# A change to a kernel

A Trainium2 kernel in raw Bass. Each change is traced through the code before it is run; then its result is given, and at the end why.

## The inputs

From the reference program:

~~~python
D_MODEL = 1024
BATCH = 1
SEQ = 256
DEPTH = 2
CHUNK = 64
N_MIXERS = 2
LRU_WIDTH = D_MODEL
LRU_BLOCKS = 8
LRU_BLOCK = LRU_WIDTH // LRU_BLOCKS
CONV_WIDTH = 4
LRU_C = 8.0
FOX_HEADS = 16
FOX_HEAD_DIM = D_MODEL // FOX_HEADS
Q_BLOCK = 2 * CHUNK
D_FF = 7 * D_MODEL // 2
N_EXPERTS = 8
TOP_K = 2
RMS_EPS = 1e-6
N_LRU = (DEPTH + 1) // 2
N_FOX = DEPTH // 2
N_DENSE = (DEPTH + 1) // 2
N_MOE = DEPTH // 2
kernel_name = "hybrid_rglru_fox_moe_trunk"
_drawn_inputs = setup_inputs
def setup_inputs(seed: int = 0) -> dict:
    key = jax.random.key(seed)
    ks = jax.random.split(key, 24)
    f32 = jnp.float32
    nrm = lambda k, shape, s: jax.random.normal(k, shape, f32) * s
    D = D_MODEL
    u = jax.random.uniform(ks[8], (N_LRU, LRU_WIDTH), f32, minval=0.9, maxval=0.999)
    a0 = u ** (1.0 / LRU_C)
    log_lambda = jnp.log(a0) - jnp.log1p(-a0)
    return {
        "x": nrm(ks[0], (BATCH, SEQ, D), 1.0),
        "norm_mix": 1.0 + nrm(ks[1], (DEPTH, D), 0.01),
        "norm_ffn": 1.0 + nrm(ks[2], (DEPTH, D), 0.01),
        "lru_w_in": nrm(ks[3], (N_LRU, D, 2 * LRU_WIDTH), D ** -0.5),
        "lru_conv_w": nrm(ks[4], (N_LRU, CONV_WIDTH, LRU_WIDTH), CONV_WIDTH ** -0.5),
        "lru_conv_b": nrm(ks[5], (N_LRU, LRU_WIDTH), 0.01),
        "lru_w_a": nrm(ks[6], (N_LRU, LRU_BLOCKS, LRU_BLOCK, LRU_BLOCK), LRU_BLOCK ** -0.5),
        "lru_b_a": nrm(ks[7], (N_LRU, LRU_WIDTH), 0.01),
        "lru_w_x": nrm(ks[9], (N_LRU, LRU_BLOCKS, LRU_BLOCK, LRU_BLOCK), LRU_BLOCK ** -0.5),
        "lru_b_x": nrm(ks[10], (N_LRU, LRU_WIDTH), 0.01),
        "lru_log_lambda": log_lambda,
        "lru_w_out": nrm(ks[11], (N_LRU, LRU_WIDTH, D), LRU_WIDTH ** -0.5),
        "fox_w_in": nrm(ks[12], (N_FOX, D, 4 * D + FOX_HEADS), D ** -0.5),
        "fox_b_f": jax.random.uniform(ks[13], (N_FOX, FOX_HEADS), f32, minval=1.0, maxval=6.0),
        "fox_q_gain": 1.0 + nrm(ks[14], (N_FOX, FOX_HEAD_DIM), 0.01),
        "fox_k_gain": 1.0 + nrm(ks[15], (N_FOX, FOX_HEAD_DIM), 0.01),
        "fox_w_out": nrm(ks[16], (N_FOX, D, D), D ** -0.5),
        "ffn_w_gate": nrm(ks[17], (N_DENSE, D, D_FF), D ** -0.5),
        "ffn_w_up": nrm(ks[18], (N_DENSE, D, D_FF), D ** -0.5),
        "ffn_w_down": nrm(ks[19], (N_DENSE, D_FF, D), D_FF ** -0.5),
        "moe_router": nrm(ks[20], (N_MOE, D, N_EXPERTS), D ** -0.5),
        "moe_w_gate": nrm(ks[21], (N_MOE, N_EXPERTS, D, D_FF), D ** -0.5),
        "moe_w_up": nrm(ks[22], (N_MOE, N_EXPERTS, D, D_FF), D ** -0.5),
        "moe_w_down": nrm(ks[23], (N_MOE, N_EXPERTS, D_FF, D), D_FF ** -0.5),
    }
def setup_inputs(seed=0):
    import zlib
    import numpy as np
    out = dict(_drawn_inputs(seed))
    spreads = {}
    factors = {'lru_b_a': 8.0, 'lru_b_x': 4.031, 'fox_q_gain': 4.012, 'fox_k_gain': 4.042}
    for name, (base, spread) in spreads.items():
        noise = np.random.default_rng([zlib.crc32(name.encode()), seed]).standard_normal(out[name].shape)
        drawn = base * np.exp(spread * noise) if base else spread * noise
        out[name] = __import__('jax').numpy.asarray(drawn.astype(out[name].dtype))
    for name, factor in factors.items():
        out[name] = (out[name] * factor).astype(out[name].dtype)
    return out
~~~

## The kernel

This version passes the check below. Parts that the changes do not touch are left out, as marked.

~~~python
from contextlib import ExitStack
import concourse.bass as bass
from concourse import mybir
P = 128
D = 1024
KT = D // P
T = 256
TT = T // P
F = 3584
CW = 512
UK = 4
FC = F // CW
H = 16
HD = D // H
E = 8
CONV = 4
LRU_C = 8.0
EPS = 1e-6
NEG = -1e30
BIG = 3e38
HR = 4
LR = 3
RR = 6
FFN_UNITS = FC * 6
N_IN = 8
N_FFN = N_IN + 4
N_FOX = N_FFN + FFN_UNITS
N_FOXOUT = N_FOX + 16
N_MOE = N_FOXOUT + 4
PAIR_UNITS = 2 * FFN_UNITS
RING, SPLIT, RUN = 10, 3, 2
SKIP = 14
TURNS = (PAIR_UNITS + PAIR_UNITS // SKIP) // RING
assert TURNS * RING == PAIR_UNITS + PAIR_UNITS // SKIP and FFN_UNITS % SPLIT == 0
F32 = mybir.dt.float32
F32R = mybir.dt.float32r
I32 = mybir.dt.int32
ALU = mybir.AluOpType
ACT = mybir.ActivationFunctionType
AX_X = mybir.AxisListType.X
def base(c):
    return 0 if c == 0 else 4 + 6 * (c - 1)
def down(c):
    return base(c + 1) + 4 if c < FC - 1 else FFN_UNITS - 2
PAIRS = 4
PAIR_W = [2 * CW, 2 * CW, 2 * CW, CW]
PAIR_U = [w // CW * 2 for w in PAIR_W]
def turns(steps, jobs=(1, 0)):
    for b in range(0, len(steps), RUN):
        for job in jobs:
            for n in steps[b:b + RUN]:
                yield job, n
def pair_table(opening=False):
    units, place = [], {}
    def stage(kind, p, steps, jobs=(1, 0)):
        width = D if kind == "D" else PAIR_W[p]
        tiles = UK * CW // width
        row, col = (p * 2 * UK, 0) if kind == "D" else (0, p * 2 * CW)
        for job, n in turns(steps, jobs):
            place[kind, job, p, n] = len(units)
            units.append((job, "GUD".index(kind), row + n * tiles, col, width))
    for p in range(PAIRS):
        steps = range(PAIR_U[p])
        if p == 0 and opening:
            for kind, job, few in OPENING_STEPS:
                stage(kind, p, few, (job,))
            continue
        stage("G", p, steps)
        if p:
            stage("D", p - 1, range(0, 2))
        stage("U", p, steps)
        if p:
            stage("D", p - 1, range(2, PAIR_U[p - 1]))
    stage("D", PAIRS - 1, range(PAIR_U[PAIRS - 1]), (0, 1))
    assert len(units) == PAIR_UNITS == len(place)
    return units, place
OPENING_STEPS = (("G", 0, range(4)), ("G", 1, range(2)), ("U", 0, range(4)), ("G", 1, range(2, 4)),
                 ("U", 1, range(4)))
TABLE, PLACE = pair_table()
# ... lines 80 to 85 stand in the diff
def slot(i):
    return PLACES[(i + i // SKIP) % RING]
LANDED = [sum(slot(j) == slot(i) for j in range(i + 1)) for i in range(PAIR_UNITS)]
PER_SLOT = [sum(slot(i) == s for i in range(PAIR_UNITS)) for s in range(RING)]
def last_in_slot(i):
    return max(j for j in range(i - PAIR_UNITS, i) if slot(j % PAIR_UNITS) == slot(i))
class Group:
    def __init__(self, i, ahead=0, opening=False):
        self.i, self.ahead, self.m0 = i, ahead, N_MOE + ahead * PAIR_UNITS
        self.table, self.place, self.heavy = (TABLE_0, PLACE_0, HEAVY_0) if opening else (TABLE, PLACE, HEAVY)
    def units(self, n):
        return at(self.m0 + n, PAIR_UNITS, self.i)
    def nth(self, n, per=1):
        return at(per * self.ahead + n, per, self.i)
    def twice(self, n):
        return at(2 * self.ahead + n, 2, self.i)
    def col(self, later=0):
        return at(2 * (self.ahead + later), 2, self.i)
    def unit(self, kind, job, p, n):
        return self.place[kind, job, p, n % PAIR_U[p]]
    def landed(self, i):
        per = PER_SLOT[slot(i)]
        return at(16 * (LANDED[i] + self.ahead * per), 16 * per, self.i)
    def split(self, n):
        return at(N_MOE + self.ahead * FFN_UNITS + n, FFN_UNITS, self.i)
def freed(group, q):
    return (HEAVY[q - SPLIT] - PAIR_UNITS if q < SPLIT else group.heavy[q - SPLIT]) + 1
def last_dense(place):
    turn, of = (place, RR) if place < RR else (place - RR, LR) if place < RR + LR else (0, HR)
    return max(n for n in range(N_MOE) if n % of == turn)
HEAVY_DONE = PLACE["D", 0, PAIRS - 1, PAIR_U[PAIRS - 1] - 1] + 1
OPENING, SECOND = Group(0, 0, True), Group(0, 1)
AHEAD = [i for i in HEAVY_0 if i < RING]
BOTH = E // 2
LOOPS, LOOPS_MAX = BOTH - 3, E - 3
NC = 2 * E
def hybrid_trunk(nc, x, norm_mix, norm_ffn, lru_w_in, lru_conv_w, lru_conv_b, lru_w_a, lru_b_a, lru_w_x, lru_b_x,
                 lru_log_lambda, lru_w_out, fox_w_in, fox_b_f, fox_q_gain, fox_k_gain, fox_w_out, ffn_w_gate,
                 ffn_w_up, ffn_w_down, moe_router, moe_w_gate, moe_w_up, moe_w_down, out):
    with ExitStack() as ctx:
        def sem(name):
            return ctx.enter_context(nc.semaphore(name))
        def sb(name, shape, dt=F32, where=None):
            return (where or ctx).enter_context(nc.sbuf_tensor(name, shape, dt))
        ps = ctx.enter_context(nc.psum_tensor("ps", [P, 8, CW], F32))
        with ExitStack() as w3:
            ring = sb("ring", [P, RING, UK * CW], where=w3)
        with ExitStack() as w4:
            lows = sb("lows", [P, RING, UK * CW], F32R, where=w4)
        raw = sb("raw", [P, RR, UK * CW])
        wlo = sb("wlo", [P, LR, UK * CW], F32R)
        whi = sb("whi", [P, HR, UK * CW], F32R)
        X = sb("X", [P, TT, D])
        with ExitStack() as r3:
            rows3 = sb("rows3", [P, 3 * D], where=r3)
        with ExitStack() as l3:
            yl_hi, yl_lo = (sb(s, [P, CW], F32R, where=l3) for s in ("yl_hi", "yl_lo"))
            sb("yl_gap", [P, D], where=l3)
            xl = sb("xl", [P, KT, HD], where=l3)
        sb("rows3_home", [P, 3 * D])
        xn = rows3[:, 0:TT * D].rearrange("p (t d) -> p t d", t=TT)
        junk = rows3[:, TT * D:]
        hT_hi = sb("hT_hi", [P, KT, T], F32R)
        hT_lo = sb("hT_lo", [P, KT, T], F32R)
        ident = sb("ident", [P, P])
        ident_r = sb("ident_r", [P, P], F32R)
# ... lines 152 to 154 left out
        mask_r = sb("mask_r", [P, T], F32R)
        head_row = sb("head_row", [P, H], F32R)
# ... lines 157 to 173 left out
        nFT = sb("nFT", [P, T], F32R)
# ... lines 175 to 198 left out
        with ExitStack() as a3:
            oT_hi = sb("oT_hi", [P, KT, T], F32R, where=a3)
            oT_lo = sb("oT_lo", [P, KT, T], F32R, where=a3)
            qT = sb("qT", [P, KT, T], where=a3)
            kT = sb("kT", [P, KT, T], where=a3)
# ... lines 204 to 206 left out
        with ExitStack() as a4:
# ... lines 208 to 220 left out
            aTl = sb("aTl", [P, 2, 2 * UK, HD], where=a4)
# ... lines 222 to 238 left out
        def light_T_bank(p):
            return ps[:, 3, 0:PAIR_W[p] // 2].rearrange("p (a g s) -> p a g s", g=2, s=HD)
# ... lines 241 to 251 left out
        par_T, xn_T, gate_r, gate_i, f_mm, f_cum, f_T, qk_T, scored, probs_T, pv_done, o_T, routed, slotted = (
            sem(s) for s in ("par_T", "xn_T", "gate_r", "gate_i", "f_mm", "f_cum", "f_T", "qk_T", "scored",
# ... lines 254 to 278 left out
        def unit_of(w, rows, col):
            return w[rows * P:(rows + UK) * P, col * CW:(col + 1) * CW].rearrange("(k p) n -> p k n", p=P)
# ... lines 281 to 291 left out
        def front_units():
            for col in (2, 3, 0, 1):
                for rows in (0, UK):
                    yield lru_w_in[0], rows, col
            for rows in (0, UK):
                for col in (0, 1):
                    yield lru_w_out[0], rows, col
            yield from swiglu_units(ffn_w_gate[0], ffn_w_up[0], ffn_w_down[0])
            for col in (0, 1, 2, 3, 4, 6, 5, 7):
                for rows in (0, UK):
                    yield fox_w_in[0], rows, col
            for rows in (0, UK):
                for col in (0, 1):
                    yield fox_w_out[0], rows, col
# ... lines 306 to 314 left out
        def _(sp):
# ... lines 316 to 319 left out
            for n, (w, rows, col) in enumerate(front_units()):
# ... lines 321 to 324 left out
                sp.dma_start(raw[:, n % RR].rearrange("p (k n) -> p k n", k=UK), unit_of(w, rows, col)
# ... lines 326 to 329 left out
            def pair_loads(group):
                experts = [slice(FIRST, FIRST + 1) if group is OPENING else None, None]
                for i in range(PAIR_UNITS):
                    job = group.table[i][0]
                    if group is OPENING and i in AHEAD:
                        continue
# ... lines 336 to 338 left out
                    if group is not OPENING or last_in_slot(i) >= 0:
                        sp.wait_ge(used, group.units(last_in_slot(i) + 1))
# ... lines 341 to 349 left out
            for i in AHEAD:
# ... lines 351 to 355 left out
                load(OPENING, i, slice(FIRST, FIRST + 1))
# ... lines 357 to 373 left out
        def _(pool):
# ... lines 375 to 388 left out
            pool.memset(nFT[:].bitcast(F32), 0.0).then_inc(consts, 1)
# ... lines 390 to 398 left out
            for half in range(2):
                for i, g in enumerate((fox_q_gain, fox_k_gain)):
                    pool.dma_start(qkg[half * HD:(half + 1) * HD, i:i + 1], g.rearrange("a d -> d a")
# ... lines 402 to 404 left out
            for cc in range(4):
# ... lines 406 to 408 left out
                pool.tensor_tensor(ssq[:, 2].rearrange("p (t h) -> p t h", t=TT),
                                   ssq[:, 2].rearrange("p (t h) -> p t h", t=TT),
                                   rstd[:, 4:6].unsqueeze(2).to_broadcast([P, TT, 8]), ALU.mult).then_inc(pow_done, 1)
# ... lines 412 to 415 left out
        def _(act):
            nxt = [1]
            def hi_to(n, group=None):
# ... lines 419 to 427 left out
                while nxt[0] < FFN_UNITS and group.heavy[nxt[0]] <= n:
                    q, i = nxt[0], group.heavy[nxt[0]]
                    act.wait_ge(arrived[slot(i)], group.landed(i))
                    act.wait_ge(used, N_MOE if group is OPENING and q < SPLIT else group.units(freed(group, q)))
# ... lines 432 to 471 left out
            def gates(ch):
                for ready, done, dst, half, bank0 in ((gate_r, sig_r, rg, 0, 4), (gate_i, sig_i, gi, KT, 6)):
                    for i in range(4):
                        c = 4 * ch + i
                        act.wait_ge(ready, 2 * (c // 2) + 2)
                        nc.scalar.activation(dst[:, c], ps[:, bank0 + i // 2, (i % 2) * T:(i % 2 + 1) * T],
# ... lines 478 to 539 left out
            for cc in range(5):
# ... lines 541 to 554 left out
                if 1 <= cc <= 4:
                    q = cc - 1
                    dst = (qT if q < 2 else kT)[:, 4 * (q % 2):4 * (q % 2) + 4]
                    act.wait_ge(qk_T, q + 1)
                    act.wait_ge(qkg_done, 1)
                    nc.scalar.activation(dst.rearrange("p c t -> p (c t)"),
# ... lines 561 to 566 left out
                if cc == 2:
                    act.wait_ge(f_T, 1)
                    nc.scalar.activation(nFT[0:H, :], ps[0:H, 0, 0:T], ACT.Copy).then_inc(fT_hi_done, 1)
# ... lines 570 to 651 left out
            def gathered_hi(group):
                act.wait_ge(m_gat, group.nth(1, 2))
                nc.scalar.activation(xg_hi[:], pair_view()[:, :, 0:P], ACT.Copy)
                nc.scalar.activation(xl[:], pair_view()[:, :, P:P + HD], ACT.Copy).then_inc(m_xh, 1)
# ... lines 656 to 663 left out
            def silu(group, p):
                act.wait_ge(used, group.units(group.unit("G", 0, p, -1) + 1))
# ... lines 666 to 671 left out
            def light_silu(group, p):
                n = PAIR_W[p] // 2
                act.wait_ge(used, group.units(group.unit("G", 1, p, -1) + 1))
# ... lines 675 to 697 left out
            def pair(group, following):
# ... lines 699 to 701 left out
                else:
                    nxt[0] = 1
                    y_to_hi(0, group.units(HEAVY_DONE - PAIR_UNITS), group.nth(0))
                    hi_to(4, group)
                    y_to_hi(1, group.units(0), group.nth(0))
# ... lines 707 to 743 left out
            y_to_hi(0, last.units(HEAVY_DONE), last.nth(1))
            y_to_hi(1, last.units(PAIR_UNITS), last.nth(1))
        @block.tensor
        def _(pe):
            mm = nc.tensor.matmul
            def tokens_unit(m, b, src, k0, tiles, dst, first, last, steps=range(UK), between=None):
                pe.wait_ge(lo_done, at(m, FFN_UNITS, b))
                for k in steps:
                    for t in range(tiles):
                        hi, lo = src(k0 + k, t)
                        mm(dst(t), hi, whi[:, m % HR, k * CW:(k + 1) * CW], start=first and k == 0, stop=False)
                        mm(dst(t), hi, wlo[:, m % LR, k * CW:(k + 1) * CW], start=False, stop=False)
                        ins = mm(dst(t), lo, whi[:, m % HR, k * CW:(k + 1) * CW], start=False, stop=last and k == UK - 1)
# ... lines 757 to 760 left out
            def landed_unit(bank):
                pe.wait_ge(landed[0], 16)
                for c in range(4):
                    dst = ps[:, bank + c // 2, (c % 2) * T:(c % 2 + 1) * T]
                    for k in range(UK):
                        if c == 0:
                            pe.wait_ge(h_f_done, k + 1)
                        ins = mm(dst, raw[:, 0, k * CW + c * P:k * CW + (c + 1) * P], h_f[:, k],
                                 start=k == 0 and c % 2 == 0, stop=False, skip_group_check=True)
                ins.then_inc(used, 1)
            def weights_unit(m, bank, half, columns=range(4)):
                pe.wait_ge(lo_done, m)
                for c in columns:
                    dst = ps[:, bank + c // 2, (c % 2) * T:(c % 2 + 1) * T]
                    for k in range(UK):
                        kk = half * UK + k
                        wh, wl = (w[:, m % n, k * CW + c * P:k * CW + (c + 1) * P] for w, n in ((whi, HR), (wlo, LR)))
                        mm(dst, wh, hT_hi[:, kk], start=half == 0 and k == 0 and c % 2 == 0, stop=False,
                           skip_group_check=True)
                        mm(dst, wh, hT_lo[:, kk], start=False, stop=False, skip_group_check=True)
                        ins = mm(dst, wl, hT_hi[:, kk], start=False, stop=half == 1 and k == UK - 1,
                                 skip_group_check=True)
                if c == 3:
                    ins.then_inc(used, 1)
            def transposes(src, done, banks=(0, 1, 2, 3), k0=0):
                for n, bank in enumerate(banks):
# ... lines 787 to 803 left out
            for t, done in enumerate((xn_done, xn_act)):
# ... lines 805 to 810 left out
            def lru_gates(ch):
                for g, (bank0, done, read) in enumerate(((4, gate_r, sig_r), (6, gate_i, sig_i))):
                    for i in range(4):
# ... lines 814 to 818 left out
                        mm(ps[:, bank0 + i // 2, (i % 2) * T:(i % 2 + 1) * T], wax[:, g, c], xc[:, c],
                           start=i % 2 == 0, stop=True, skip_group_check=True).then_inc(done, 1)
# ... lines 821 to 863 left out
            stream_transposes(1, 1)
            ffn_half(N_FFN + 1, 2, 0)
            pe.wait_ge(h_lo, 16)
            ffn_half(N_FFN + 2, 0, 1)
            ffn_half(N_FFN + 3, 2, 1)
            for c in range(1, FC):
                n = N_FFN + base(c)
                pe.wait_ge(f_silu, 2 * c)
                ffn_half(n, 0, 0)
                if c == 1:
                    ffn_transposes(0)
                ffn_half(n + 1, 0, 1)
                pe.wait_ge(f_alo, c)
                for half in range(2):
                    ffn_half(n + 2 + half, 2, half)
                ffn_down(c - 1, 0)
                ffn_transposes(c)
                ffn_down(c - 1, 1)
            pe.wait_ge(f_alo, FC)
            ffn_down(FC - 1, 0)
            ffn_down(FC - 1, 1, (0, 1))
            stream_transposes(2, 0)
            ffn_down(FC - 1, 1, (2, 3))
            def qk_transposes(q):
                pe.wait_ge(qn_done, q + 1)
                src = xn[:, q % 2].rearrange("p (t n) -> p t n", t=TT)
                for c in range(4):
                    for t in range(TT):
                        ins = nc.tensor.transpose(ps[:, 2 * q + c // 2, (c % 2) * T + t * P:(c % 2) * T + (t + 1) * P],
                                                  src[:, t, c * P:(c + 1) * P], ident[:])
                ins.then_inc(qk_T, 1)
            def right_half(step):
                if step == UK - 1:
                    stream_transposes(2, 1)
            def forget_gates(step):
                for q in range(2 * step, 2 * step + 2):
                    t, k = q // KT, q % KT
                    for n, a in enumerate(of_hT(k, t)):
                        ins = mm(ps[:, 7, t * 2 * H:(t + 1) * 2 * H], a, wf2[:, k], start=q == 0 and n == 0,
                                 stop=k == KT - 1 and n == 1, skip_group_check=True)
                if step == 7:
                    ins.then_inc(f_mm, 1)
            for cc in range(5):
                if cc == 3:
                    pe.wait_ge(f_negF, 1)
                    pe.wait_ge(qk_done, 1)
                    for t in range(TT):
                        ins = nc.tensor.transpose(ps[0:H, 0, t * P:(t + 1) * P], nF[:, t], ident[:])
                    ins.then_inc(f_T, 1)
                if cc == 4:
                    pe.wait_ge(fT_lo_done, 1)
                for half in range(2):
                    if cc == 0:
                        pe.wait_ge(h_lo, 16 + 4 * half + 4)
                    if cc == 1 and half == 0:
                        pe.wait_ge(small_lo, 2)
                    tokens_unit(N_FOX + 2 * cc + half, None, of_hT, UK * half, TT,
                                lambda t: ps[:, 2 * (cc % 4) + t], half == 0, half == 1,
                                between={0: right_half, 1: forget_gates}.get(cc) if half == 0 else None)
                if cc == 2:
                    pe.wait_ge(f_log, 1)
                    mm(ps[:, 7, 64:64 + H], upper[:], fx[:, 7, 0], start=True, stop=True, skip_group_check=True)
                    mm(ps[:, 7, 64 + H:64 + 2 * H], ones[:], fx[:, 7, 0], start=False, stop=False, skip_group_check=True)
                    mm(ps[:, 7, 64 + H:64 + 2 * H], upper[:], fx[:, 7, 1], start=False, stop=True,
                       skip_group_check=True).then_inc(f_cum, 1)
# ... lines 929 to 958 stand in the diff
                    pe.wait_ge(exped, 8 * i + (4, 6, 8)[r % 3])
                    for a in range(4):
                        ins = nc.tensor.transpose(ps[:, 3 * (1 - i % 2) + r % 3, a * P:(a + 1) * P],
                                                  probs[i % 2][:, 4 * (r % 3) + a], ident[:])
                    ins.then_inc(probs_T, 1)
# ... lines 964 to 975 stand in the diff
                                 skip_group_check=True)
                    ins.then_inc(pv_done, 1)
            def fox_unit(n, *steps):
                tokens_unit(N_FOX + 10 + n, None, of_hT, UK * (n % 2), TT, lambda t: ps[:, 6 + t], n % 2 == 0,
                            n % 2 == 1, steps or range(UK))
            def gated(t, k):
                return sg[k // UK][:, t, (k % UK) * P:(k % UK + 1) * P]
            def out_unit(n, *steps):
                pe.wait_ge(o_lo, 2 * (n // 2) + 2)
                tokens_unit(N_FOXOUT + n, None,
                            lambda k, t: (oT_hi[:, k, t * P:(t + 1) * P], oT_lo[:, k, t * P:(t + 1) * P]),
                            UK * (n // 2), TT, lambda t: ps[:, X_BANKS[n % 2] + t], n // 2 == 0, n // 2 == 1,
# ... lines 988 to 1005 stand in the diff
            probs_transposes(2)
            fox_unit(1, 1)
            values(1)
            fox_unit(1, 2)
            values(2)
            probs_transposes(3)
            fox_unit(1, 3)
            probs_transposes(4)
            values(3)
            probs_transposes(5)
            pe.wait_ge(g_sig, 2)
            fox_unit(2, 0)
            values(4)
            fox_unit(2, 1)
            pe.wait_ge(o_done, 8)
# ... lines 1021 to 1038 stand in the diff
            values(6)
            fox_unit(4, 1)
            values(7)
            probs_transposes(9)
            fox_unit(4, 2)
            values(8)
            probs_transposes(10)
            fox_unit(4, 3)
            transposes(gated, o_T, O_BANKS[0:2], 0)
            values(9)
            fox_unit(5, 0)
            probs_transposes(11)
            fox_unit(5, 1)
            values(10)
            fox_unit(5, 2)
            values(11)
            fox_unit(5, 3)
            out_unit(0)
            out_unit(1, 0, 1)
            pe.wait_ge(o_done, 32)
            transposes(gated, o_T, O_BANKS[2:4], UK)
            out_unit(1, 2, 3)
            out_unit(2)
            def keep_busy(count):
                for n in range(count):
                    mm(ps[:, 4 + n % 2], ident_r[:], hT_hi[:, 0:2].rearrange("p k t -> p (k t)"), start=True,
                       stop=True)
            def router(ks):
                for k in ks:
                    pe.wait_ge(h_lo, 24 + k + 1)
                    for t in range(TT):
                        hi, lo = of_hT(k, t)
                        for n, a in enumerate((hi, lo)):
                            ins = mm(ps[:, 7, t * 2 * E:(t + 1) * 2 * E], a, rw2[:, k],
                                     start=t == 0 and k == 0 and n == 0, stop=k == KT - 1 and n == 1,
                                     skip_group_check=True)
                return ins
            out_unit(3, 0, 1)
            stream_transposes(3, 0)
            out_unit(3, 2, 3)
            router(LEFT)
            stream_transposes(3, 1)
            keep_busy(3)
            router(RIGHT).then_inc(routed, 1)
            keep_busy(8)
            pe.wait_ge(picked, 1)
            sel = tk[:, 9]
            mm(ps[:, 7, 64:64 + E], ones[:], sel[:, 0], start=True, stop=False, skip_group_check=True)
            mm(ps[:, 7, 64:64 + E], ones[:], sel[:, 1], start=False, stop=True,
               skip_group_check=True).then_inc(slotted, 1)
            mm(ps[:, 6, 32:32 + E], upper[:], sel[:, 0], start=True, stop=True, skip_group_check=True)
            mm(ps[:, 6, 40:40 + E], ones[:], sel[:, 0], start=False, stop=False, skip_group_check=True)
            mm(ps[:, 6, 40:40 + E], upper[:], sel[:, 1], start=False, stop=True,
               skip_group_check=True).then_inc(slotted, 1)
            keep_busy(10)
            def gather(group, part):
                pe.wait_ge(m_S, group.nth(1))
                h = (hn_hi, hn_lo)[part]
                bank = 0 if group is OPENING and part else 4
                for k in range(KT):
                    for t in range(TT):
                        ins = mm(ps[:, bank + k // 2, k % 2 * T:(k % 2 + 1) * T], h[:, t, k * P:(k + 1) * P], S[:, t],
                                 start=k % 2 == 0 and t == 0, stop=t == 1, skip_group_check=True)
                ins.then_inc(m_gat, 1)
            def scatter_one(bank, job, j, t):
                rows = slice(j * HD, (j + 1) * HD) if job else slice(0, P)
                cols = slice(0, CW) if job else slice(j * CW, (j + 1) * CW)
                for q, y in enumerate((y_hi[job], y_lo[job])):
                    ins = mm(ps[:, bank], ST[rows, job, t * P:(t + 1) * P], y[rows, cols], start=job == 0 and q == 0,
# ... lines 1108 to 1114 left out
            def selection_transposes(group):
                for job in range(2):
                    for t in range(TT):
                        mm(ps[:, 0, job * T + t * P:job * T + (t + 1) * P], S[:, t, job * P:(job + 1) * P],
                           ident_r[:], start=job == 0 and t == 0, stop=True, skip_group_check=True)
                for job in range(2):
                    for t in range(TT):
                        ins = mm(ps[:, 1, 2 * job:2 * job + 2], S[:, t, job * P:(job + 1) * P].bitcast(F32),
                                 cols[:, TT + t], start=job == 0 and t == 0, stop=t == 1, skip_group_check=True)
# ... lines 1124 to 1140 left out
            def heavy_unit(group, i, src, bank, first, last):
# ... lines 1142 to 1145 left out
                for k in range(tiles):
                    hi, lo = src(k)
                    for h in range(width // CW):
                        cols = slice(k * width + h * CW, k * width + (h + 1) * CW)
                        mm(ps[:, bank + h], hi, w_hi[:, cols], start=first and k == 0, stop=False)
                        mm(ps[:, bank + h], hi, w_lo[:, cols], start=False, stop=False)
                        ins = mm(ps[:, bank + h], lo, w_hi[:, cols], start=False, stop=last and k == tiles - 1)
                ins.then_inc(used, 1)
            def light_unit(group, i, src, bank, first, last):
# ... lines 1155 to 1158 left out
                for k in range(tiles):
                    for g in range(2):
                        cols = slice(k * width + g * half, k * width + (g + 1) * half)
                        ins = mm(ps[g * HD:(g + 1) * HD, bank, 0:half], src(k), ring[:, slot(i), cols],
                                 start=first and k == 0, stop=last and k == tiles - 1, skip_group_check=True)
# ... lines 1164 to 1254 left out
            for n in range(6):
                mm(ps[:, 4 + n % 2, 0:T], ident_r[:], mask_r[:], start=True, stop=True)
# ... lines 1257 to 1273 left out
        def _(dve):
# ... lines 1275 to 1382 left out
            def z_to_lo(g):
                cs = slice(4 * g, 4 * g + 4)
# ... lines 1385 to 1400 left out
            for g in range(2):
                cs = slice(4 * g, 4 * g + 4)
# ... lines 1403 to 1416 left out
            nc.vector.tensor_copy(ident_r[:], ident[:]).then_inc(const_r, 1)
            nc.vector.tensor_tensor(head_row[:], ident[:, 0:H], ident[:, 32:32 + H], ALU.add).then_inc(const_r, 1)
            nc.vector.tensor_copy(mask_r[:], mask[:]).then_inc(const_r, 1)
            nc.vector.tensor_copy(iota2[:].rearrange("p (q s) -> p q s", q=2),
                                  iota[:, 0:HD].unsqueeze(1).to_broadcast([P, 2, HD])).then_inc(const_r, 1)
            dve.wait_ge(small_in, 16 * 7)
            nc.vector.tensor_scalar(qkg[:, 0:1], qkg[:, 0:1], float(HD) ** -0.5, None, ALU.mult).then_inc(qkg_done, 1)
# ... lines 1424 to 1458 left out
            dve.wait_ge(used, N_FOX)
            add_to_x(6, 1)
            transposed_lo(2, RIGHT)
            stream_mean_squares(2, 0)
            stream_mean_squares(2, 1)
            dve.wait_ge(pow_done, 3)
            link(nc.vector.tensor_tensor(rms2, rstd[:, 4:6], rstd[:, 4:6], ALU.mult))
            link(nc.vector.tensor_scalar(rms2, rms2, 1.0 / HD, None, ALU.mult))
            for cc in range(5):
                m = N_FOX + 2 * cc + 1
                bank = 2 * (cc % 4)
                lo_to(m + 2)
                if cc < 4:
                    dve.wait_ge(squared, cc + 1)
                    nc.vector.tensor_reduce(ssq[:, 0], junk[:].rearrange("p (h d) -> p h d", d=HD), AX_X, ALU.add
                                            ).then_inc(ssq_done, 1)
                    dve.wait_ge(ssq_done, 2 * cc + 1)
                    for t in range(TT):
                        heads = slice(8 * t, 8 * t + 8)
                        ins = nc.vector.tensor_scalar(ssq[:, 1, heads], ssq[:, 0, heads], rms2[:, t:t + 1], EPS,
                                                      ALU.mult, ALU.add)
                    ins.then_inc(ssq_done, 1)
                if cc == 1:
                    dve.wait_ge(f_mm, 1)
                    for part in range(2):
                        for t in range(TT):
                            c0 = (2 * t + part) * H
                            ins = nc.vector.scalar_tensor_tensor(out=fx[:, 0, t], in0=ps[:, 7, c0:c0 + H],
                                                                 scalar=rstd[:, 4 + t:5 + t],
                                                                 in1=fx[:, 0, t] if part else bf[:], op0=ALU.mult,
                                                                 op1=ALU.add)
                        link(ins)
                    nc.vector.scalar_tensor_tensor(out=fx[:, 1], in0=fx[:, 0], scalar=-1.0, in1=fx[:, 0], op0=ALU.mult,
                                                   op1=ALU.min).then_inc(f_neg, 1)
                    dve.wait_ge(f_exp, 1)
                    half_log = log1p(fx[:, 2], (fx[:, 3], fx[:, 4], fx[:, 5]))
                    link(nc.vector.tensor_scalar(fx[:, 6], fx[:, 0], 0.0, None, ALU.min))
                    nc.vector.scalar_tensor_tensor(out=fx[:, 7], in0=half_log, scalar=-2.0, in1=fx[:, 6], op0=ALU.mult,
                                                   op1=ALU.add).then_inc(f_log, 1)
                elif cc < 4:
                    lo_to(m + 3)
                if cc < 4:
                    dve.wait_ge(pow_done, 3 + 2 * cc + 2)
                    nc.vector.tensor_tensor(xn[:, cc % 2].rearrange("p (h d) -> p h d", d=HD),
                                            ps[:, bank:bank + 2].rearrange("p b (h d) -> p (b h) d", d=HD),
                                            ssq[:, 2].unsqueeze(2).to_broadcast([P, TT * 8, HD]), ALU.mult
                                            ).then_inc(qn_done, 1)
                if cc == 1:
                    lo_to(m + 3)
                    dve.wait_ge(f_cum, 1)
                    nc.vector.tensor_scalar(nF[:].rearrange("p t h -> p (t h)"), ps[:, 7, 64:64 + 2 * H], -1.0, None,
                                            ALU.mult).then_inc(f_negF, 1)
                if cc == 2:
                    dve.wait_ge(fT_hi_done, 1)
                    nc.vector.tensor_tensor(nFT[32:32 + H, :], ps[0:H, 0, 0:T], nFT[0:H, :].bitcast(F32),
                                            ALU.subtract).then_inc(fT_lo_done, 1)
            def row_max_first(i):
                a = 3 * (1 - i % 2)
                dve.wait_ge(scored, 2 * i + 1)
                nc.vector.tensor_reduce(nm[:, i, 0:4], ps[:, a].rearrange("p (j k) -> p j k", k=P), AX_X, ALU.max,
                                        negate=True).then_inc(nmax, 1)
            def row_max_second(i):
                a = 3 * (1 - i % 2)
                dve.wait_ge(scored, 2 * i + 2)
                nc.vector.tensor_reduce(nm[:, i, 4:8],
# ... lines 1524 to 1537 stand in the diff
                                                       scalar=rinv[:, i, r:r + 1], in1=g, op0=ALU.mult,
                                                       op1=ALU.mult).then_inc(o_done, 1)
            def outputs_T_lo(*rounds):
                for r in rounds:
                    dve.wait_ge(o_hi, r + 1)
                    nc.vector.tensor_tensor(oT_lo[:, 2 * r:2 * r + 2].rearrange("p k t -> p (k t)"), ps[:, O_BANKS[r]],
                                            oT_hi[:, 2 * r:2 * r + 2].rearrange("p k t -> p (k t)").bitcast(F32),
                                            ALU.subtract).then_inc(o_lo, 1)
            row_max_first(0)
            row_max_second(0)
            row_max_first(1)
            lo_to(N_FOX + 13)
            row_max_second(1)
            lo_to(N_FOX + 14)
            outputs(0)
            row_max_first(2)
            outputs(1)
            lo_to(N_FOX + 15)
            row_max_second(2)
            row_max_first(3)
            row_max_second(3)
            lo_to(N_FOXOUT)
            outputs_T_lo(0, 1)
            lo_to(N_FOXOUT + 1)
            outputs(2)
            outputs(3)
            lo_to(N_FOXOUT + 3)
            outputs_T_lo(2, 3)
            def gained(j):
                cols = slice(j * CW, (j + 1) * CW)
                if j == 0:
                    dve.wait_ge(gb_in, 16)
                dve.wait_ge(x_done, 5 + j)
                nc.vector.tensor_tensor(xn[:, :, cols], X[:, :, cols], gb[:, cols].unsqueeze(1).to_broadcast([P, TT, CW]),
                                        ALU.mult).then_inc(hn_done, 1)
            for j in range(2):
                dve.wait_ge(used, N_FOXOUT + j + 3)
                add_to_x(X_BANKS[j], j)
                gained(j)
                if j == 0:
                    transposed_lo(3, LEFT)
                    stream_mean_squares(3, 0)
            rank = tk[:, 1]
            for t in range(TT):
                ins = nc.vector.tensor_scalar(rank[:, t], iota[:, 0:E], -1.0, float(E + 1), ALU.mult, ALU.add)
            link(ins)
            nc.vector.tensor_scalar(rank[:, 0, FIRST:FIRST + 1], rank[:, 0, FIRST:FIRST + 1], float(2 * E * T), None,
                                    ALU.add)
            link(nc.vector.tensor_tensor(order[:], iota[:, 0:E].unsqueeze(2).to_broadcast([P, E, E]),
                                         iota[:, 0:E].unsqueeze(1).to_broadcast([P, E, E]), ALU.is_gt))
            transposed_lo(3, RIGHT)
            stream_mean_squares(3, 1)
            def bc(a):
                return a.unsqueeze(2).to_broadcast([P, TT, E])
            dve.wait_ge(routed, 1)
            halves = ps[:, 7, 0:TT * 2 * E].rearrange("p (t h e) -> p t h e", t=TT, h=2)
            logits = tk[:, 0]
            link(nc.vector.tensor_copy(tk[:, 10], halves[:, :, 0]))
            link(nc.vector.tensor_tensor(logits, halves[:, :, 1], tk[:, 10], ALU.add))
            def theirs(a):
                return a.unsqueeze(2).to_broadcast([P, TT, E, E])
            def own(a):
                return a.unsqueeze(3).to_broadcast([P, TT, E, E])
            above, level = prod[:, 0:TT], prod[:, TT:2 * TT]
            nc.vector.tensor_tensor(level, theirs(logits), own(logits), ALU.is_equal)
            link(nc.vector.tensor_tensor(above, theirs(logits), own(logits), ALU.is_gt))
            link(nc.vector.tensor_tensor(level, level, order[:].unsqueeze(1).to_broadcast([P, TT, E, E]), ALU.mult))
# ... lines 1605 to 1612 left out
            def by_rank(rows):
                n = rows.stop - rows.start
                link(nc.vector.tensor_tensor(prod[:, rows], vals[:, rows].unsqueeze(2).to_broadcast([P, n, E, E]),
                                             order[:].unsqueeze(1).to_broadcast([P, n, E, E]), ALU.mult))
                link(nc.vector.tensor_reduce(ranked[:, rows].rearrange("p v r -> p (v r)"),
                                             prod[:, rows].rearrange("p v r e -> p (v r) e"), AX_X, ALU.add))
# ... lines 1619 to 1626 left out
            mark(nc.vector.tensor_tensor(order[:], srt[:, 0].unsqueeze(1).to_broadcast([P, E, E]),
                                         srt[:, 0].unsqueeze(2).to_broadcast([P, E, E]), ALU.is_ge))
# ... lines 1629 to 1632 left out
            link(nc.vector.tensor_tensor(order[:], srt[:, 1].unsqueeze(1).to_broadcast([P, E, E]),
                                         iota[:, 0:E].unsqueeze(2).to_broadcast([P, E, E]), ALU.is_equal))
            by_rank(slice(4, 5))
# ... lines 1636 to 1639 left out
            by_rank(slice(0, 2))
# ... lines 1641 to 1656 left out
            def expert_weights():
# ... lines 1658 to 1664 left out
                by_rank(slice(2, 4))
                nc.vector.tensor_copy(cols[:, TT:2 * TT], ranked[:, 2:4, 0:E:BOTH]).then_inc(m_col, 1)
            def expert_lists():
# ... lines 1668 to 1672 left out
                nc.vector.tensor_scalar(tab[:, 0:2, E + 1:NC:2], ranked[:, 0:2, BOTH:E], -float(HD), None, ALU.add)
                nc.vector.tensor_copy(in_pairs(ids[:, E:NC]), by_size(ranked[:, 4]))
                nc.vector.tensor_scalar(srt[:, 0], vals[:, 5], float(P) + 0.5, None, ALU.is_gt)
                link(nc.vector.tensor_scalar(srt[:, 1], vals[:, 5], float(HD) + 0.5, None, ALU.is_gt))
# ... lines 1677 to 1703 left out
            def product(group, p):
                n, bank = PAIR_W[p], 4
                dve.wait_ge(used, group.units(group.unit("U", 0, p, -1) + 1))
# ... lines 1707 to 1714 left out
            def light_product(group, p):
                n = PAIR_W[p] // 2
                dve.wait_ge(used, group.units(group.unit("U", 1, p, -1) + 1))
                dve.wait_ge(l_silu, group.nth(p + 1, PAIRS))
                nc.vector.tensor_tensor(gl[:, 0:n], gl[:, 0:n], ps[:, 7, 0:n], ALU.mult).then_inc(l_act, 1)
            def light_rows(group):
                bank = 0 if group is OPENING else 4
                dve.wait_ge(m_xl, group.nth(1))
                nc.vector.tensor_tensor(xl[:], ps[:, bank:bank + 4].rearrange("p b n -> p (b n)").rearrange(
                    "p (k c) -> p k c", c=2 * P)[:, :, P:P + HD], xl[:], ALU.add).then_inc(m_xs, 1)
# ... lines 1725 to 1796 left out
def kernel(**inputs):
# ... lines 1798 to 1803 left out
    for name in _INS:
        a = _np.ascontiguousarray(inputs[name])
        arrays[f"in_{name}_dram"] = a
        args.append(nc.dram_tensor(f"in_{name}_dram", a.shape, _mybir.dt.from_np(a.dtype), kind="ExternalInput").ap())
    for i, (shape, dtype) in enumerate(_OUTS):
        dt = _mybir.dt.from_np(_np.dtype(dtype))
        args.append(nc.dram_tensor(f"out_{i}_dram", shape, dt, kind="ExternalOutput").ap())
# ... lines 1811 to 1813 left out
~~~

## The check

Each version is built for the chip and then run in the instruction-level simulator with its race detector on. The run must end, and the outputs must be finite and agree with the reference within bounds. A version can fail by a data race, a semaphore race, a deadlock, NaN or inf, wrong values, a read of memory that it has not written, or a refusal by the build. The simulator fills memory that was never written with NaN and refuses most reads of bytes that still belong to an earlier tile. The race detector takes semaphore waits and drains, with what follows from them, as order. Queue order serves between TensorE's matmuls and transposes, except in the row-tile case below; on another engine it does not order a compute instruction's write after an earlier compute instruction's read, whatever the distance. It also counts as data races, when nothing orders them, two engines on one PSUM bank and 32-partition quadrant, reads included; two matmuls from different row tiles of one tiling mode into one bank and quadrant; and two Pool instructions in which different Q7 cores both read or both write the same 16 partitions, the cores being counted from each operand's start partition. A wait on an engine's compute instruction covers its earlier compute instructions. Most reads of SBUF or PSUM bytes last written under another tensor's name are refused, padding included.

## Change 1, to the kernel above

~~~diff
--- before.py
+++ after.py
@@ -80,6 +80,9 @@
 TABLE_0, PLACE_0 = pair_table(True)
 HEAVY, HEAVY_0 = ([i for i, unit in enumerate(table) if unit[0] == 0] for table in (TABLE, TABLE_0))
 FIRST = 1
+def head(i, qt, r):
+    c, p = (2 * i + r % 2, r // 2) if qt else (4 * (i // 2) + r, i % 2)
+    return 2 * c + p
 def at(count, per, i):
     return count if i is None else i * per + count
 PLACES = (2, 3, 4, 5, 9, 7, 0, 1, 8, 6)
@@ -929,30 +932,25 @@
                 if 1 <= cc <= 4:
                     qk_transposes(cc - 1)
             def scores(i, *parts):
-                s, p = i // 2, i % 2
-                rows = slice(p * HD, (p + 1) * HD)
-                for qt in range(TT):
-                    for part in range(1 + qt):
-                        if qt + part not in parts:
-                            continue
-                        bank = 3 * (1 - i % 2) + qt + part
-                        js = range(4) if qt == 0 else range(2 * part, 2 * part + 2)
-                        w = (qt + 1) * P
-                        for n, j in enumerate(js):
-                            h = 8 * s + 2 * j + p
-                            mm(ps[:, bank, n * w:(n + 1) * w], head_row[:, h:h + 1].to_broadcast([P, P]), nFT[:, 0:w],
-                               start=n == 0, stop=False, skip_group_check=True)
-                        mm(ps[:, bank].rearrange("p (j k) -> p j k", k=w)[:, :, w - P:w], ident_r[:],
-                           mask_r[:, P:T].unsqueeze(1).to_broadcast([P, CW // w, P]), start=False, stop=False,
-                           skip_group_check=True)
-                        for n, j in enumerate(js):
-                            c = 4 * s + j
-                            dst = ps[:, bank, n * w:(n + 1) * w]
-                            qs = slice(qt * P, (qt + 1) * P)
-                            ins = mm(dst, qT[rows, c, qs], kT[rows, c, 0:w], start=False, stop=True,
-                                     skip_group_check=True)
-                        if part == qt:
-                            ins.then_inc(scored, 1)
+                units = []
+                for part in parts:
+                    qt = int(part > 0)
+                    bank = 3 * (1 - i % 2) + part
+                    heads = range(4) if qt == 0 else range(2 * part - 2, 2 * part)
+                    w = (qt + 1) * P
+                    for n, r in enumerate(heads):
+                        h = head(i, qt, r)
+                        mm(ps[:, bank, n * w:(n + 1) * w], head_row[:, h:h + 1].to_broadcast([P, P]), nFT[:, 0:w],
+                           start=n == 0, stop=False, skip_group_check=True)
+                        units.append((n, h, qt, ps[:, bank, n * w:(n + 1) * w]))
+                    mm(ps[:, bank].rearrange("p (j k) -> p j k", k=w)[:, :, w - P:w], ident_r[:],
+                       mask_r[:, P:T].unsqueeze(1).to_broadcast([P, CW // w, P]), start=False, stop=False,
+                       skip_group_check=True)
+                for _, h, qt, dst in sorted(units, key=lambda u: u[0:2]):
+                    rows = slice(h % 2 * HD, (h % 2 + 1) * HD)
+                    ins = mm(dst, qT[rows, h // 2, qt * P:(qt + 1) * P], kT[rows, h // 2, 0:(qt + 1) * P], start=False,
+                             stop=True, skip_group_check=True)
+                ins.then_inc(scored, 1)
             def probs_transposes(*rounds):
                 for r in rounds:
                     i = r // 3
@@ -964,12 +962,12 @@
             def values(*rounds):
                 for r in rounds:
                     i = r // 3
-                    s, p, qt = i // 2, i % 2, int(r % 3 > 0)
+                    qt = int(r % 3 > 0)
                     pe.wait_ge(pT_done, r + 1)
                     for a in range(4):
                         j = a if qt == 0 else 2 * (r % 3 - 1) + a // 2
                         kt = 0 if qt == 0 else a % 2
-                        h = 8 * s + 2 * j + p
+                        h = head(i, qt, j)
                         vs = slice(h * HD, (h + 1) * HD)
                         dst = ps[:, 3 * (1 - i % 2), (4 * qt + j) * HD:(4 * qt + j + 1) * HD]
                         ins = mm(dst, pT[:, r % 2, a], V[:, kt, vs], start=r % 3 == 0 and a == 0, stop=kt == qt,
@@ -988,18 +986,17 @@
                             steps or range(UK))
             pe.wait_ge(qk_done, 3)
             pe.wait_ge(const_r, 3)
-            scores(0, 0, 1)
+            scores(0, 0)
             pe.wait_ge(qk_done, 4)
             fox_unit(0, 0)
-            scores(0, 2)
+            scores(0, 1, 2)
             fox_unit(0, 1)
             pe.wait_ge(v_done, 2)
             scores(1, 0)
             fox_unit(0, 2)
-            scores(1, 1)
             probs_transposes(0)
             fox_unit(0, 3)
-            scores(1, 2)
+            scores(1, 1, 2)
             probs_transposes(1)
             fox_unit(1, 0)
             values(0)
@@ -1021,18 +1018,16 @@
             scores(2, 0)
             values(5)
             fox_unit(2, 2)
-            scores(2, 1)
             fox_unit(2, 3)
-            scores(2, 2)
+            scores(2, 1, 2)
             probs_transposes(6)
             fox_unit(3, 0)
             pe.wait_ge(o_done, 16)
             scores(3, 0)
             probs_transposes(7)
             fox_unit(3, 1)
-            scores(3, 1)
             fox_unit(3, 2, 3)
-            scores(3, 2)
+            scores(3, 1, 2)
             probs_transposes(8)
             pe.wait_ge(v_done, 4)
             fox_unit(4, 0)
@@ -1524,14 +1519,14 @@
                                         ps[:, a + 1:a + 3].rearrange("p b (j k) -> p (b j) k", k=T), AX_X,
                                         ALU.max, negate=True).then_inc(nmax, 1)
             def outputs(i):
-                s, p = i // 2, i % 2
+                s = i // 2
                 dve.wait_ge(exped, 8 * i + 8)
                 link(nc.vector.reciprocal(rinv[:, i], sm[:, i]))
                 dve.wait_ge(pv_done, 3 * i + 3)
                 dve.wait_ge(g_sig, 2 * s + 2)
                 for qt in range(TT):
                     for j in range(4):
-                        h = 8 * s + 2 * j + p
+                        h = head(i, qt, j)
                         g = sg[s][:, qt, (h - 8 * s) * HD:(h - 8 * s + 1) * HD]
                         r = 4 * qt + j
                         nc.vector.scalar_tensor_tensor(out=g, in0=ps[:, 3 * (1 - i % 2), r * HD:(r + 1) * HD],
~~~

### Trace

1. The hunks, in order.
- Hunk 1 adds `head(i, qt, r)`, which maps a round, a query tile and a position to a head index.
- Hunk 2 rewrites `scores`: bank `3 * (1 - i % 2) + part`; per part, bias and mask matmuls first; all q·k matmuls collected in `units`, sorted by `(n, h)` and issued last; one `scored` increment per call. It touches `ps` banks 0-5, `head_row`, `nFT`, `ident_r`, `mask_r`, `qT`, `kT`.
- Hunk 3: `values` takes `h` from `head`; this moves the `V` columns `vs`.
- Hunk 4: calls become `scores(0, 0)`, `scores(0, 1, 2)`, `scores(1, 0)`, `scores(1, 1, 2)`.
- Hunk 5: the same regrouping for i = 2 and 3.
- Hunk 6: `outputs` takes `h` from `head`; this moves the `sg[s]` columns.

2. Does `head` cover every head once per query tile? For qt = 0, c = 4(i//2) + r and p = i % 2, the old formula. i=0 gives 0,2,4,6; i=1 gives 1,3,5,7; i=2 gives 8,10,12,14; i=3 gives 9,11,13,15. For qt = 1, c = 2i + r%2 and p = r//2. i=0 gives 0,2,1,3; i=1 gives 4,6,5,7; i=2 gives 8,10,9,11; i=3 gives 12,14,13,15. Each list covers 0-15 once.

3. Which row tiles write each bank? `rows = slice(h % 2 * HD, ...)`. Part 0 has one parity, i % 2, as before. Part 1 has r = 0,1, so p = 0 and rows 0:64. Part 2 has r = 2,3, so p = 1 and rows 64:128. For `scores(0, 1, 2)` the units are (0,0,bank 4), (1,2,bank 4), (0,1,bank 5), (1,3,bank 5). Sorted, the order is h = 0, 1, 2, 3: bank 4 tile 0, bank 5 tile 64, bank 4 tile 0, bank 5 tile 64. For i=1 the order is h = 4,5,6,7 on banks 1,2,1,2; i=2 uses 4,5,4,5; i=3 has h = 12..15 on 1,2,1,2. The Trainium skill, "PSUM — Partial Sum Buffer", forbids different row tiles on one bank at once; here each bank receives one 64-row tile per call. The bias and mask matmuls use 128 rows, another tiling mode, so queue order serves for them.

4. Do different row tiles meet on one bank across rounds? Bank 3 gets tile 0 for i=0 and i=2; bank 0 gets tile 64 for i=1 and i=3, both unchanged. Banks 4 and 1 now always get tile 0; banks 5 and 2 always tile 64. So inside attention no bank sees two 64-row tiles. Before the change bank 5 had tile 0 and bank 1 tile 64. The later 64-row writer is `scatter_one` with `job` = 1; its bank is passed from lines left out. It follows `gather`'s wait on `m_S`, whose producer is left out; PE's earlier `pe.wait_ge(o_done, 32)` follows `exped` 32 and through it the last scores.

5. Accumulation flags. `start=n == 0` sits on the first bias matmul of each bank. That clears the bits of that bank only. The second bias finds clear bits and overwrites its columns; mask and q·k then add. In `scores(i, 1, 2)` the start on the second bank falls between the first bank's mask and its q·k matmuls, but it is another bank, so the first keeps its bits. Widths: qt=0 is 4 × 128 = 512, qt=1 is 2 × 256 = 512, one bank each. The mask view `[:, :, w - P:w]` is the old one.

6. Semaphore `scored`. Old code incremented at qt=0 and at qt=1, part=1: two per i. New code increments once per call, with two calls per i: 1,2 for i=0, then 3,4, 5,6, 7,8. `row_max_first` waits for `2 * i + 1`, met by the last q·k matmul into bank a. `row_max_second` waits for `2 * i + 2`, met by the last sorted unit. The Trainium skill, "TensorE: Matmul & The Clock Gate", states that matmuls start and end in program order, so one increment on the last tile covers both banks. The totals stay at 8.

7. Moved reads of `kT`, `qT` and writes to banks 3-5 at i=0. ACT copies `qk_T` round q into `qT` or `kT`: q=2 fills `kT[:, 0:4]`, q=3 fills `kT[:, 4:8]`. `qk_transposes(q)` uses banks 2q and 2q+1, so q=2 uses 4,5 and q=3 uses 6,7. `scores(0, 0)` runs after `qk_done` 3, reads c = 0..3 and writes bank 3, as the old part 0 did. Part 1 moves later, behind `pe.wait_ge(qk_done, 4)`. `scores(0, 1, 2)` reads c = 0,1; i=1 reads c = 2,3; i=2 reads c = 4,5; i=3 reads c = 6,7, all after that wait and all written under `qT`/`kT`. Both row halves of a column block come from the same ACT copy.

8. Later moves of part 1. In each round part 1 moves to the old position of part 2, so its writes gain waits and lose none: no wait line is removed in hunks 4 and 5. For i=1, the writes to bank 1 now follow `probs_transposes(0)`. Its destination is `3 * (1 - 0) + 0` = bank 3, with a wait on `exped` 4, which depends only on `scored` 1. For i=2, `scores(2, 1, 2)` follows `pe.wait_ge(o_done, 8)` and `values(5)`, and precedes `probs_transposes(6)`. For i=3, `probs_transposes(7)` writes bank 4 and waits on `exped` 8·2+6 = 22, fed by `scored` 6, already issued; `scores(3, 1, 2)` writes banks 1,2 after `o_done` 16. No PE wait between the old and new position needs the moved matmuls, because their old increment came only with part 2. No cycle forms.

9. `values`. With qt=1, j = 2(r%3 − 1) + a//2: round 1 has j = 0,1 (bank a+1), round 2 has j = 2,3 (bank a+2), matching `range(2 * part - 2, 2 * part)`. So `h = head(i, 1, j)` is the head scored at that position. `V` columns: i=0 and 1 read heads 0-7, i=2 and 3 read heads 8-15, the same halves as before. `values(0)` follows `v_done` 2 and `values(6)` follows `v_done` 4. `dst` and flags do not depend on h.

10. `outputs`. `h - 8 * s` stays in 0..7: i=1, qt=1 gives 4,6,5,7; i=3 gives 4,6,5,7. `g` is updated in place, so each (qt, head) must be hit once. For qt=1, i=0 takes 0-3 and i=1 takes 4-7, disjoint; qt=0 is unchanged. `rinv[:, i, r]` and the `ps` column are indexed by position r = 4qt + j, as is `nm[:, i, 4:8]`. Readers of `sg` need both rounds of a half: the first `transposes(gated, ...)` follows `o_done` 16, the second `o_done` 32.

11. The ACT exponentials are left out; whether they use a head index is not printed. The printed `nm`, `sm`/`rinv` and `probs` are positional, and the forget bias enters in `scores` through `head_row[:, h]` with the new h, in range 0..15.

12. Weighing. Head maps agree in `scores`, `values` and `outputs`; counts are unchanged; moved matmuls only go later. The riskiest new access is the alternating q·k matmuls from row tiles 0 and 64, closed by `bank = 3 * (1 - i % 2) + part` together with `p = r // 2`, which gives each tile its own bank. The version is expected to pass.

Verdict before the run: it passes the check (chance of passing: 90 in 100).

### Result

The version passed the check. It also gave the right result on a Trainium2 chip.

## Why change 1 passed

A near version failed with a data race:

~~~text
PsumBankConflict: PSUM bank conflict (core 0): PE WRITE(ps) and the earlier PE WRITE(ps) both use PSUM bank 3, partitions 0-31, and nothing orders them: the earlier instruction is PE instruction #1892 and engine PE is only synchronized with PE instructions through #1830. PSUM collision: two Tensor Engine matmuls from different row tiles (stationary operands at SBUF partitions 0 and 64, tiling mode 64x128) write the same PSUM bank quadrant (partitions 0-127 and 0-127) without ordering. The PE array runs different row tiles of one tiling mode concurrently; on trn2 this is NRT error 1004 (PSUM_COLLISION) at 4 or more fp32 columns per matmul and silently wrong sums at 1-2 columns.
[cut]
~~~

From that version to this one (the hunks that bear on the fault; 2 others are left out):

~~~diff
--- before.py
+++ after.py
@@ -81,6 +81,7 @@
 HEAVY, HEAVY_0 = ([i for i, unit in enumerate(table) if unit[0] == 0] for table in (TABLE, TABLE_0))
 FIRST = 1
-def head(i, r):
-    return 4 * i + 2 * (r % 2) + r // 2
+def head(i, qt, r):
+    c, p = (2 * i + r % 2, r // 2) if qt else (4 * (i // 2) + r, i % 2)
+    return 2 * c + p
 def at(count, per, i):
     return count if i is None else i * per + count
@@ -939,15 +940,15 @@
                     w = (qt + 1) * P
                     for n, r in enumerate(heads):
-                        h = head(i, r)
+                        h = head(i, qt, r)
                         mm(ps[:, bank, n * w:(n + 1) * w], head_row[:, h:h + 1].to_broadcast([P, P]), nFT[:, 0:w],
                            start=n == 0, stop=False, skip_group_check=True)
-                        units.append((r % 2, r // 2, qt, ps[:, bank, n * w:(n + 1) * w]))
+                        units.append((n, h, qt, ps[:, bank, n * w:(n + 1) * w]))
                     mm(ps[:, bank].rearrange("p (j k) -> p j k", k=w)[:, :, w - P:w], ident_r[:],
                        mask_r[:, P:T].unsqueeze(1).to_broadcast([P, CW // w, P]), start=False, stop=False,
                        skip_group_check=True)
-                for c, p, qt, dst in sorted(units, key=lambda u: u[0:2]):
-                    rows = slice(p * HD, (p + 1) * HD)
-                    ins = mm(dst, qT[rows, 2 * i + c, qt * P:(qt + 1) * P], kT[rows, 2 * i + c, 0:(qt + 1) * P],
-                             start=False, stop=True, skip_group_check=True)
+                for _, h, qt, dst in sorted(units, key=lambda u: u[0:2]):
+                    rows = slice(h % 2 * HD, (h % 2 + 1) * HD)
+                    ins = mm(dst, qT[rows, h // 2, qt * P:(qt + 1) * P], kT[rows, h // 2, 0:(qt + 1) * P], start=False,
+                             stop=True, skip_group_check=True)
                 ins.then_inc(scored, 1)
             def probs_transposes(*rounds):
~~~

The fragile place is the q·k matmuls in `scores`. They use 64-row tiles, `rows = slice(h % 2 * HD, (h % 2 + 1) * HD)`, with no wait between them. The deciding rule is in the Trainium skill, "PSUM — Partial Sum Buffer", and the message repeats it: different row tiles must not write one bank at once, and queue order does not separate them.

`c, p = (2 * i + r % 2, r // 2) if qt else (4 * (i // 2) + r, i % 2)` gives each bank one parity. Part 0 puts four heads in one bank, all with p = i % 2. Part 1 has r = 0,1 (rows 0:64) and part 2 has r = 2,3 (rows 64:128), each in its own bank, so the alternating issue order is safe.

The near version used `units.append((r % 2, r // 2, ...))` for qt = 0 as well. In `scores(0, 0)`, bank 3·(1 − 0) + 0 = 3, r = 0..3 gave p = 0,0,1,1, sorted to partitions 0, 64, 0, 64. That matches the message: bank 3, partitions 0 and 64, mode 64x128. The pair is likely the first two of those matmuls. The version that passed also gave the right result on the chip.

The trace in hindsight. The forecast was right. Step 3 decided it: one row tile per bank per call, with "Part 0 has one parity, i % 2", the property the near version lacked.

Step 4 rested on left-out lines for the bank of `scatter_one` and the producer of `m_S`; step 11 rested on the unprinted ACT exponentials. The pass settles both for the simulator's check: no conflict was reported, and the values agreed with the reference.

To carry over. When heads are regrouped across 64-row matmul tiles, list the start partition of every matmul into each PSUM bank for each query tile separately. With no wait or drain between its matmuls, a bank that holds four heads needs one row tile just as much as a bank that holds two.
